# Even two-bank split of the token axis in the q, k, u and GLU products, merged PSUM evacuations, and a later GLU weight load

A Trainium2 kernel in raw Bass, reviewed for correctness before it was run.

## The reference

~~~python
import math
import jax, jax.numpy as jnp
from jax import lax
import numpy as np
D_MODEL = 1024
BATCH = 1
SEQ = 512
DEPTH = 1
DEC_BATCH = 8
DEC_SEQ = 8
PAST_LEN = 2048
PAGE_SIZE = 128
ATT_WIDTH = D_MODEL // 2
SSM_WIDTH = D_MODEL - ATT_WIDTH
HEAD_DIM = 64
N_HEADS = ATT_WIDTH // HEAD_DIM
BRANCHES = ((128, 1), (512, 4), (2048, 16))
MAX_WINDOW = 2048
BLK = 128
SSM_GROUP = 16
N_SSM_GROUPS = SSM_WIDTH // SSM_GROUP
SSM_STATE = 64
DT_MIN = 0.001
DT_MAX = 0.1
PEER_HEADS = 8
N_KEYS = 128
N_EXPERTS = N_KEYS * N_KEYS
PEER_TOPK = 16
D_KEY = 256
PEER_BLOCK = 128
PLE_DIM = 256
ALPHA = (2 * DEPTH) ** 0.25
BETA = (8 * DEPTH) ** -0.25
LN_EPS = 1e-5
kernel_name = "hybrid_s5_dilated_peer_decoder_step"
def _alibi_slopes():
    return 2.0 ** (-8.0 * jnp.arange(1, N_HEADS + 1, dtype=jnp.float32) / N_HEADS)
def _layer_norm(x, g, b):
    xf = x.astype(jnp.float32)
    mu = jnp.mean(xf, -1, keepdims=True)
    var = jnp.mean(jnp.square(xf - mu), -1, keepdims=True)
    return ((xf - mu) * lax.rsqrt(var + LN_EPS)).astype(x.dtype) * g + b
def _rms_norm(x, g):
    xf = x.astype(jnp.float32)
    return (xf * lax.rsqrt(jnp.mean(xf * xf, -1, keepdims=True) + LN_EPS)).astype(x.dtype) * g
def _in_proj(x, w_in, b_in):
    B, T, _ = x.shape
    proj = x @ w_in + b_in
    q, k, v, u = jnp.split(proj, [ATT_WIDTH, 2 * ATT_WIDTH, 3 * ATT_WIDTH], axis=-1)
    heads = lambda t: t.reshape(B, T, N_HEADS, HEAD_DIM)
    return heads(q), heads(k), heads(v), u.reshape(B, T, N_SSM_GROUPS, SSM_GROUP)
def _dilated_branch_prompt(q, k, v, window, dilation, slopes):
    B, S, H, E = q.shape
    L = S // dilation
    steps = window // dilation
    nb = -(-L // BLK)
    Lp = nb * BLK
    def to_sub(t):
        t = t.reshape(B, L, dilation, H, E).transpose(0, 2, 1, 3, 4)
        t = jnp.pad(t, ((0, 0), (0, 0), (0, Lp - L), (0, 0), (0, 0)))
        return t.reshape(B, dilation, nb, BLK, H, E)
    def with_prev(t):
        prev = jnp.pad(t[:, :, :-1], ((0, 0), (0, 0), (1, 0), (0, 0), (0, 0), (0, 0)))
        return jnp.concatenate([prev, t], axis=3)
    qs = to_sub(q)
    kk = with_prev(to_sub(k))
    vv = with_prev(to_sub(v))
    s = jnp.einsum('bdnqhe,bdnkhe->bdnhqk', qs, kk).astype(jnp.float32) * (E ** -0.5)
    qi = jnp.arange(BLK)[:, None]
    kj = jnp.arange(2 * BLK)[None, :]
    delta = qi - kj + BLK
    jglob = jnp.arange(nb)[:, None, None] * BLK - BLK + kj[None]
    valid = (delta >= 0) & (delta <= steps) & (jglob >= 0)
    bias = -slopes[:, None, None] * (dilation * delta).astype(jnp.float32)
    s = jnp.where(valid[None, None, :, None], s + bias[None, None, None], -jnp.inf)
    lse = jax.nn.logsumexp(s, axis=-1)
    p = jnp.exp(s - lse[..., None])
    o = jnp.einsum('bdnhqk,bdnkhe->bdnqhe', p.astype(vv.dtype), vv)
    o = o.reshape(B, dilation, Lp, H, E)[:, :, :L].transpose(0, 2, 1, 3, 4).reshape(B, S, H, E)
    lse = lse.transpose(0, 1, 2, 4, 3).reshape(B, dilation, Lp, H)[:, :, :L]
    lse = lse.transpose(0, 2, 1, 3).reshape(B, S, H)
    return o, lse
def _dilated_branch_sample(q, kc, vc, window, dilation, slopes):
    B, T, H, E = q.shape
    W = kc.shape[1] - T
    steps = window // dilation
    m = jnp.arange(steps + 1)
    rows = W + jnp.arange(T)[:, None] - dilation * m[None, :]
    valid = rows >= 0
    rows = jnp.maximum(rows, 0)
    kg = jnp.take(kc, rows, axis=1)
    vg = jnp.take(vc, rows, axis=1)
    s = jnp.einsum('bthe,btmhe->bhtm', q, kg).astype(jnp.float32) * (E ** -0.5)
    bias = -slopes[:, None, None] * (dilation * m).astype(jnp.float32)[None, None, :]
    s = jnp.where(valid[None, None], s + bias, -jnp.inf)
    lse = jax.nn.logsumexp(s, axis=-1)
    p = jnp.exp(s - lse[..., None])
    o = jnp.einsum('bhtm,btmhe->bthe', p.astype(vg.dtype), vg)
    return o, lse.transpose(0, 2, 1)
def _merge_branches(outs, lses):
    w = jax.nn.softmax(jnp.stack(lses, 0), axis=0)
    return jnp.einsum('rbth,rbthe->bthe', w.astype(outs[0].dtype), jnp.stack(outs, 0))
def _attn_prompt(q, k, v):
    slopes = _alibi_slopes()
    outs, lses = [], []
    for window, dilation in BRANCHES:
        o, l = _dilated_branch_prompt(q, k, v, window, dilation, slopes)
        outs.append(o)
        lses.append(l)
    return _merge_branches(outs, lses)
def _attn_sample(q, kc, vc):
    slopes = _alibi_slopes()
    outs, lses = [], []
    for window, dilation in BRANCHES:
        o, l = _dilated_branch_sample(q, kc, vc, window, dilation, slopes)
        outs.append(o)
        lses.append(l)
    return _merge_branches(outs, lses)
def _ssm(u, h0_re, h0_im, lam_re, lam_im, log_dt, b_re, b_im, c_re, c_im, d_skip):
    f32 = jnp.float32
    dt = jnp.exp(log_dt.astype(f32))[:, None]
    lr, li = lam_re.astype(f32), lam_im.astype(f32)
    mag = jnp.exp(lr * dt)
    a_re = mag * jnp.cos(li * dt)
    a_im = mag * jnp.sin(li * dt)
    den = lr * lr + li * li
    nr = a_re - 1.0
    z_re = (nr * lr + a_im * li) / den
    z_im = (a_im * lr - nr * li) / den
    uf = u.astype(f32)
    bu_re = jnp.einsum('btgp,gnp->btgn', uf, b_re.astype(f32))
    bu_im = jnp.einsum('btgp,gnp->btgn', uf, b_im.astype(f32))
    x_re = z_re * bu_re - z_im * bu_im
    x_im = z_re * bu_im + z_im * bu_re
    h0r, h0i = h0_re.astype(f32), h0_im.astype(f32)
    x_re = x_re.at[:, 0].add(a_re * h0r - a_im * h0i)
    x_im = x_im.at[:, 0].add(a_re * h0i + a_im * h0r)
    def combine(e1, e2):
        a1r, a1i, b1r, b1i = e1
        a2r, a2i, b2r, b2i = e2
        return (a2r * a1r - a2i * a1i, a2r * a1i + a2i * a1r,
                a2r * b1r - a2i * b1i + b2r, a2r * b1i + a2i * b1r + b2i)
    elems = (jnp.broadcast_to(a_re, x_re.shape), jnp.broadcast_to(a_im, x_re.shape), x_re, x_im)
    _, _, h_re, h_im = lax.associative_scan(combine, elems, axis=1)
    y = (jnp.einsum('btgn,gpn->btgp', h_re, c_re.astype(f32))
         - jnp.einsum('btgn,gpn->btgp', h_im, c_im.astype(f32))
         + d_skip.astype(f32) * uf)
    return y, h_re[:, -1], h_im[:, -1]
def _peer(h, w_pq, sub_keys1, sub_keys2, peer_u, peer_v):
    B, T, D = h.shape
    x = h.reshape(B * T, D)
    n = x.shape[0]
    nblk = -(-n // PEER_BLOCK)
    x = jnp.pad(x, ((0, nblk * PEER_BLOCK - n), (0, 0))).reshape(nblk, PEER_BLOCK, D)
    def block(xb):
        q = (xb @ w_pq).reshape(PEER_BLOCK, PEER_HEADS, 2, D_KEY // 2)
        s1 = jnp.einsum('thk,nk->thn', q[:, :, 0], sub_keys1).astype(jnp.float32)
        s2 = jnp.einsum('thk,nk->thn', q[:, :, 1], sub_keys2).astype(jnp.float32)
        v1, i1 = lax.top_k(s1, PEER_TOPK)
        v2, i2 = lax.top_k(s2, PEER_TOPK)
        cand = (v1[..., :, None] + v2[..., None, :]).reshape(PEER_BLOCK, PEER_HEADS, PEER_TOPK * PEER_TOPK)
        sc, ci = lax.top_k(cand, PEER_TOPK)
        e = (jnp.take_along_axis(i1, ci // PEER_TOPK, -1) * N_KEYS
             + jnp.take_along_axis(i2, ci % PEER_TOPK, -1))
        g = jax.nn.softmax(sc, axis=-1)
        u = peer_u[e]
        v = peer_v[e]
        a = jax.nn.gelu(jnp.einsum('td,thkd->thk', xb, u).astype(jnp.float32))
        return jnp.einsum('thk,thkd->td', (g * a).astype(v.dtype), v)
    out = lax.map(block, x)
    return out.reshape(-1, D)[:n].reshape(B, T, D)
def _layer_tail(x, att, ssm_y, p, w_glu, b_glu, g_att_out, g_ssm_out, w_out, b_out,
                ln1_g, ln1_b, w_pq, sub_keys1, sub_keys2, peer_u, peer_v,
                w_ple, w_ple_gate, ln2_g, ln2_b):
    B, T, _ = x.shape
    z = jax.nn.gelu(ssm_y.reshape(B, T, SSM_WIDTH)).astype(x.dtype)
    ssm_out = z * jax.nn.sigmoid(z @ w_glu + b_glu)
    mixed = jnp.concatenate([_rms_norm(att.reshape(B, T, ATT_WIDTH), g_att_out),
                             _rms_norm(ssm_out, g_ssm_out)], axis=-1)
    h = _layer_norm(ALPHA * x + mixed @ w_out + b_out, ln1_g, ln1_b)
    ple = jax.nn.sigmoid(h @ w_ple_gate) * (p @ w_ple)
    ffn = _peer(h, w_pq, sub_keys1, sub_keys2, peer_u, peer_v)
    return _layer_norm(ALPHA * h + ffn + ple, ln2_g, ln2_b)
def setup_inputs(seed: int = 0) -> dict:
    key = jax.random.key(seed)
    ks = jax.random.split(key, 36)
    f32 = jnp.float32
    nrm = lambda i, shape, scale=1.0: scale * jax.random.normal(ks[i], shape, f32)
    w_buf = min(MAX_WINDOW, PAST_LEN)
    L = DEPTH
    col_scale = jnp.concatenate([jnp.ones((2 * ATT_WIDTH,), f32), jnp.full((ATT_WIDTH,), BETA, f32),
                                 jnp.ones((SSM_WIDTH,), f32)])
    return {
        "x_prompt": nrm(0, (BATCH, SEQ, D_MODEL)),
        "x_sample": nrm(1, (DEC_BATCH, DEC_SEQ, D_MODEL)),
        "cache_k": nrm(2, (L, DEC_BATCH, w_buf, N_HEADS, HEAD_DIM)),
        "cache_v": nrm(3, (L, DEC_BATCH, w_buf, N_HEADS, HEAD_DIM), BETA),
        "state_ssm_re": nrm(4, (L, DEC_BATCH, N_SSM_GROUPS, SSM_STATE), 0.5),
        "state_ssm_im": nrm(5, (L, DEC_BATCH, N_SSM_GROUPS, SSM_STATE), 0.5),
        "p_prompt": nrm(6, (L, BATCH, SEQ, PLE_DIM)),
        "p_sample": nrm(7, (L, DEC_BATCH, DEC_SEQ, PLE_DIM)),
        "w_in": nrm(8, (L, D_MODEL, 3 * ATT_WIDTH + SSM_WIDTH), D_MODEL ** -0.5) * col_scale,
        "b_in": nrm(9, (L, 3 * ATT_WIDTH + SSM_WIDTH), 0.02),
        "lam_re": -0.5 + nrm(10, (L, N_SSM_GROUPS, SSM_STATE), 0.01),
        "lam_im": jnp.pi * jnp.arange(SSM_STATE, dtype=f32) + nrm(11, (L, N_SSM_GROUPS, SSM_STATE), 0.01),
        "log_dt": jax.random.uniform(ks[12], (L, N_SSM_GROUPS), f32, math.log(DT_MIN), math.log(DT_MAX)),
        "ssm_b_re": nrm(13, (L, N_SSM_GROUPS, SSM_STATE, SSM_GROUP), (2 * SSM_GROUP) ** -0.5),
        "ssm_b_im": nrm(14, (L, N_SSM_GROUPS, SSM_STATE, SSM_GROUP), (2 * SSM_GROUP) ** -0.5),
        "ssm_c_re": nrm(15, (L, N_SSM_GROUPS, SSM_GROUP, SSM_STATE), (2 * SSM_STATE) ** -0.5),
        "ssm_c_im": nrm(16, (L, N_SSM_GROUPS, SSM_GROUP, SSM_STATE), (2 * SSM_STATE) ** -0.5),
        "ssm_d": nrm(17, (L, N_SSM_GROUPS, SSM_GROUP)),
        "w_glu": nrm(18, (L, SSM_WIDTH, SSM_WIDTH), SSM_WIDTH ** -0.5),
        "b_glu": nrm(19, (L, SSM_WIDTH), 0.02),
        "g_att_out": 1.0 + nrm(20, (L, ATT_WIDTH), 0.02),
        "g_ssm_out": 1.0 + nrm(21, (L, SSM_WIDTH), 0.02),
        "w_out": nrm(22, (L, D_MODEL, D_MODEL), BETA * D_MODEL ** -0.5),
        "b_out": nrm(23, (L, D_MODEL), 0.02),
        "ln1_g": 1.0 + nrm(24, (L, D_MODEL), 0.02),
        "ln1_b": nrm(25, (L, D_MODEL), 0.02),
        "w_pq": nrm(26, (L, D_MODEL, PEER_HEADS * D_KEY), D_MODEL ** -0.5),
        "sub_keys1": nrm(27, (L, N_KEYS, D_KEY // 2), (D_KEY // 2) ** -0.5),
        "sub_keys2": nrm(28, (L, N_KEYS, D_KEY // 2), (D_KEY // 2) ** -0.5),
        "peer_u": nrm(29, (L, N_EXPERTS, D_MODEL), D_MODEL ** -0.5),
        "peer_v": nrm(30, (L, N_EXPERTS, D_MODEL), BETA),
        "w_ple": nrm(31, (L, PLE_DIM, D_MODEL), PLE_DIM ** -0.5),
        "w_ple_gate": nrm(32, (L, D_MODEL, D_MODEL), D_MODEL ** -0.5),
        "ln2_g": 1.0 + nrm(33, (L, D_MODEL), 0.02),
        "ln2_b": nrm(34, (L, D_MODEL), 0.02),
    }
def reference(x_prompt, x_sample, cache_k, cache_v, state_ssm_re, state_ssm_im, p_prompt, p_sample,
              w_in, b_in, lam_re, lam_im, log_dt, ssm_b_re, ssm_b_im, ssm_c_re, ssm_c_im, ssm_d,
              w_glu, b_glu, g_att_out, g_ssm_out, w_out, b_out, ln1_g, ln1_b,
              w_pq, sub_keys1, sub_keys2, peer_u, peer_v, w_ple, w_ple_gate, ln2_g, ln2_b):
    yp, ys = x_prompt, x_sample
    w_keep = min(MAX_WINDOW, x_prompt.shape[1])
    kp_l, vp_l, srp_l, sip_l, ks_l, vs_l, srs_l, sis_l = [], [], [], [], [], [], [], []
    for i in range(DEPTH):
        ssm_params = (lam_re[i], lam_im[i], log_dt[i], ssm_b_re[i], ssm_b_im[i],
                      ssm_c_re[i], ssm_c_im[i], ssm_d[i])
        tail_params = (w_glu[i], b_glu[i], g_att_out[i], g_ssm_out[i], w_out[i], b_out[i],
                       ln1_g[i], ln1_b[i], w_pq[i], sub_keys1[i], sub_keys2[i], peer_u[i], peer_v[i],
                       w_ple[i], w_ple_gate[i], ln2_g[i], ln2_b[i])
        q, k, v, u = _in_proj(yp, w_in[i], b_in[i])
        att = _attn_prompt(q, k, v)
        h0 = jnp.zeros((yp.shape[0], N_SSM_GROUPS, SSM_STATE), jnp.float32)
        sy, hr, hi = _ssm(u, h0, h0, *ssm_params)
        kp_l.append(k[:, -w_keep:])
        vp_l.append(v[:, -w_keep:])
        srp_l.append(hr)
        sip_l.append(hi)
        yp = _layer_tail(yp, att, sy, p_prompt[i], *tail_params)
        q, k, v, u = _in_proj(ys, w_in[i], b_in[i])
        kc = jnp.concatenate([cache_k[i].astype(k.dtype), k], axis=1)
        vc = jnp.concatenate([cache_v[i].astype(v.dtype), v], axis=1)
        att = _attn_sample(q, kc, vc)
        sy, hr, hi = _ssm(u, state_ssm_re[i], state_ssm_im[i], *ssm_params)
        ks_l.append(k)
        vs_l.append(v)
        srs_l.append(hr)
        sis_l.append(hi)
        ys = _layer_tail(ys, att, sy, p_sample[i], *tail_params)
    return (yp, ys, jnp.stack(kp_l), jnp.stack(vp_l), jnp.stack(srp_l), jnp.stack(sip_l),
            jnp.stack(ks_l), jnp.stack(vs_l), jnp.stack(srs_l), jnp.stack(sis_l))
_drawn_inputs = setup_inputs
def setup_inputs(seed=0):
    import zlib
    import numpy as np
    out = dict(_drawn_inputs(seed))
    spreads = {}
    factors = {'lam_re': 4.061,
     'b_glu': 4.82,
     'g_att_out': 2.884,
     'g_ssm_out': 2.812,
     'ln2_g': 2.831,
     'ln2_b': 2.852}
    for name, (base, spread) in spreads.items():
        noise = np.random.default_rng([zlib.crc32(name.encode()), seed]).standard_normal(out[name].shape)
        drawn = base * np.exp(spread * noise) if base else spread * noise
        out[name] = __import__('jax').numpy.asarray(drawn.astype(out[name].dtype))
    for name, factor in factors.items():
        out[name] = (out[name] * factor).astype(out[name].dtype)
    return out
~~~

## The kernel before

This version passed the check below.

Parts that the change does not touch are left out, as marked.

~~~python
from contextlib import ExitStack
import numpy as np
import concourse.bass as bass
from concourse import mybir
F32 = mybir.dt.float32
U32 = mybir.dt.uint32
ALU = mybir.AluOpType
ACT = mybir.ActivationFunctionType
AX = mybir.AxisListType
P = 128
D = 1024
DC = D // P
AW = 512
CT = AW // P
NH, HD = 8, 64
SEQ, NB, NT = 512, 8, 8
ST = NB * NT
TOK = SEQ + ST
QB = SEQ // P
BLOCKS = QB + 1
PAST = 2048
BRANCHES = ((128, 1), (512, 4), (2048, 16))
NG, GC, NS = 32, 16, 64
SJ = NG * NS // P
COLD = (PAST - 512) // 2
NK = COLD + 512
KT = NK // P
SK = NK + ST
PLE = 256
PH, PK = 8, 16
EXP = PH * PK
NKEY = 128
ALPHA = 2.0 ** 0.25
EPS = 1e-5
RING = 8
HALF = RING // 2
PAIR = 2
STEPS = QB * EXP + EXP // 2
TWO_PI = 2.0 * np.pi
TP_HI = 6.28125
TP_LO = TWO_PI - TP_HI
ROUND = 1.5 * 2.0 ** 23
NEG = -3.0e38
def column(i, at, n):
    return slice(i * RING + at, i * RING + at + n) if isinstance(i, int) else bass.ds(i * RING + at, n)
def block_of(half_turn):
    return half_turn * HALF // EXP
def turns(engine, h0, h1, half_turn):
    if h0 % 2 and h0 < h1:
        half_turn(h0 // 2, 1)
        h0 += 1
    if h1 - h0 >= 4:
        with engine.Fori(h0 // 2, h1 // 2) as i:
            for x in range(2):
                half_turn(i, x)
        h0 = h1 // 2 * 2
    for h in range(h0, h1):
        half_turn(h // 2, h % 2)
def tokens_of(b):
    return b * P, (P if b < QB else ST)
def k_turn(b):
    return 2 * b - (b > 0)
def v_turn(b):
    return 2 * b + 2 - (b == NB - 1)
CACHE_TURNS = sorted([("k", b) for b in range(NB)] + [("v", b) for b in range(NB)],
                     key=lambda x: k_turn(x[1]) if x[0] == "k" else v_turn(x[1]))
PART_SLOT = [3, 0, 1, 2]
OUT_BANK = [0, 4, 4, 0, 4]
GLU_BEFORE = {NB - 3: 0, NB - 2: 2}
GLU_AFTER = {NB - 3: 1, NB - 2: 3}
SSM_OUT_AT = NB - 4
def order_of_work():
# ... lines 73 to 100 left out
    def gate(b):
# ... lines 102 to 104 left out
        for half in range(2):
            order.append(("gate", b, half))
            experts(1)
            order.append(("gate_out", b, half))
            experts(2 if b < 2 else 3)
    for b in range(3):
        gate(b)
# ... lines 112 to 118 left out
ORDER = order_of_work()
def build(nc, A):
    ctx = ExitStack()
    with ctx:
        def sb(name, shape, dt=F32):
            return ctx.enter_context(nc.sbuf_tensor(name, shape, dt))
        def sem(name):
            return ctx.enter_context(nc.semaphore(name))
        W = sb("W", [P, 4, 4096])
        R = sb("R", [P, 16384])
        E = sb("E", [P, 19456])
# ... lines 130 to 225 left out
        bank = ctx.enter_context(nc.psum_tensor("bank", [P, 8, 512], F32))
# ... lines 227 to 239 left out
        proj_full = sem("proj_full")
        q_done, k_done, v_done, u_done = (sem(n) for n in ("q_done", "k_done", "v_done", "u_done"))
        dve_chain, act_chain, pool_chain = sem("dve_chain"), sem("act_chain"), sem("pool_chain")
        trig_arg, trig_done, exp_done = sem("trig_arg"), sem("trig_done"), sem("exp_done")
# ... lines 244 to 272 left out
        PROJ = ([("q", c) for c in range(CT)] + [("k", c) for c in range(CT)]
                + [("v", b) for b in range(BLOCKS)] + [("u", c) for c in range(CT)])
        UNITS = [(qb, h) for qb in range(QB) for h in range(NH)]
        block = ctx.enter_context(nc.Block())
        @block.sync
        def _(sp):
            def load(dst, src, s):
                sp.dma_start(dst, src).then_inc(s, 16)
            def columns(w, c0, c1):
                return w.rearrange("p (c n) -> p c n", c=DC)[:, :, c0:c1]
            load(columns(W[:, PART_SLOT[0], :], 0, P), columns(A["w_in"][0], 0, P), in_w_first)
            load(xT, A["xT"], in_x)
            load(lam[:, :, :], A["lam"], in_lam)
            load(cols[:, :], A["cols"], in_cols)
            load(columns(W[:, PART_SLOT[0], :], P, 512), columns(A["w_in"][0], P, 512), in_w[0])
            load(W[:, PART_SLOT[1], :], A["w_in"][1], in_w[1])
# ... lines 289 to 297 left out
            sp.wait_ge(proj_full, CT)
            load(Bt, A["Bt"], in_Bt)
            sp.wait_ge(v_done, BLOCKS)
            for b in range(BLOCKS):
                t0, n = tokens_of(b)
                sp.dma_start(A["v_out"][t0:t0 + n, :], vS[0:n, b, :]).then_inc(kv_left, 16)
            sp.wait_ge(k_done, CT)
            sp.dma_start(A["k_out"], kT).then_inc(kv_left, 16)
            sp.wait_ge(proj_full, len(PROJ))
            load(sbias[0:ST], A["sbias"], in_sb)
            sp.wait_ge(sc_biased, len(UNITS))
            for n, (kind, b) in enumerate(CACHE_TURNS):
                if n == 1:
                    sp.wait_ge(y_used, 4 * QB)
                if n >= 3:
                    what, b0 = CACHE_TURNS[n - 3]
                    sp.wait_ge(ss_full if what == "k" else so_full, b0 + 1)
                if kind == "k":
                    load(kcS[n % 3], A["kc"][b][:, :, 0:NK], in_cache[n % 3])
                else:
                    load(vcS[n % 3], A["vc"][b][:, 0:KT, :], in_cache[n % 3])
                if n == 2:
                    sp.wait_ge(sbu_full, 2)
                    load(glu, A["glu"], in_glu)
            sp.wait_ge(glu_full, CT)
            load(W[:, 3, :], A["w_pq"][0], in_pq[0])
            sp.wait_ge(ss_full, NB)
            load(wout[0], A["w_out"][0].rearrange("p (c n) -> p c n", c=DC), in_out[0])
            sp.wait_ge(so_full, NB - 1)
            load(wout[1], A["w_out"][1].rearrange("p (c n) -> p c n", c=DC), in_out[1])
            sp.wait_ge(kv_left, 16 * (BLOCKS + 1))
            sp.wait_ge(qblk_set, 1)
            sp.wait_ge(sy_used, 1)
            for b in range(BLOCKS):
                t0, n = tokens_of(b)
                load(hS[0:n, b, :], A["x_rows"][t0:t0 + n, :], in_xr)
            load(keysT, A["keysT"], in_keys)
            sp.wait_ge(so_full, NB)
            load(rows1, A["rows1"], in_rows1)
            load(W[:, 0, :], A["w_pq"][1], in_pq[1])
            sp.wait_ge(so_turned, NB)
            load(W[:, 1, :], A["w_pq"][2], in_pq[2])
            sp.wait_ge(sq_full, 1)
# ... lines 341 to 365 left out
        def _(pool):
# ... lines 367 to 390 left out
            for t in range(NT):
                pr = h0[:, 0, :, :] if t == 0 else vr[:, :, :, t - 1]
                pi = h0[:, 1, :, :] if t == 0 else vi[:, :, :, t - 1]
                tt(u1[:, 0], pr, wide(0, NB), ALU.mult)
                tt(u1[:, 1], pi, wide(1, NB), ALU.mult)
# ... lines 396 to 411 left out
                        pool.indirect_dma_start(
                            ring[r], None, A["uv"],
                            bass.IndirectOffsetOnAxis(ap=stage[:, half, s:s + 1], axis=0),
                        ).then_inc(landed[r], 16)
        @block.tensor
        def _(pe):
            mm = nc.tensor.matmul
            pe.wait_ge(in_x, 16)
            def wait_used(n):
                kind, c = PROJ[n]
                pe.wait_ge({"q": q_done, "k": k_done, "v": v_done, "u": u_done}[kind], c + 1)
            for n, (kind, c) in enumerate(PROJ):
                part = "qkvu".index(kind)
                if n == 0:
                    pe.wait_ge(in_w_first, 16)
                elif n == 1:
                    pe.wait_ge(in_w[0], 16)
                elif c == 0:
                    pe.wait_ge(in_w[part], 16)
                if n >= 2:
                    wait_used(n - 2)
                a, s = bank[:, 2 * (n % 2), :], bank[:, 2 * (n % 2) + 1, 0:ST]
                w = W[:, PART_SLOT[part], :].rearrange("p (c n) -> p c n", c=DC)
                if kind == "v":
                    t0, m = tokens_of(c)
                    for k in range(DC):
                        last = mm(a[0:m], xT[:, k, t0:t0 + m], w[:, k, :], start=(k == 0), stop=(k == DC - 1))
                else:
                    for k in range(DC):
                        mm(a, w[:, k, c * P:c * P + P], xT[:, k, 0:SEQ], start=(k == 0), stop=(k == DC - 1))
                    for k in range(DC):
                        last = mm(s, w[:, k, c * P:c * P + P], xT[:, k, SEQ:TOK], start=(k == 0), stop=(k == DC - 1))
                last.then_inc(proj_full, 1)
            def scores(i):
                qb, h = UNITS[i]
                p0, c = 64 * (h % 2), h // 2
                if i >= 2:
                    pe.wait_ge(sc_biased, i - 1)
                mm(bank[:, i % 2, 0:P * (qb + 1)], qT[p0:p0 + 64, c, qb * P:qb * P + P],
                   kT[p0:p0 + 64, c, 0:P * (qb + 1)], start=True, stop=True).then_inc(sc_full, 1)
            def turn_probs(i):
                qb, _ = UNITS[i]
                pe.wait_ge(p_ready, i + 1)
                if i >= 2:
                    pe.wait_ge(pt_ready, i - 1)
                for k in range(qb + 1):
                    last = nc.tensor.transpose(bank[:, 2 + i % 2, k * P:k * P + P],
                                               pbuf[:, i % 2, k * P:k * P + P], ident[:, :])
                last.then_inc(p_turned, 1)
            def values(i):
                qb, h = UNITS[i]
                pe.wait_ge(pt_ready, i + 1)
                if i >= 1:
                    pe.wait_ge(o_normed, i)
                o = bank[:, 4, 0:HD]
                for k in range(qb + 1):
                    last = mm(o, ptS[:, i % 2, k * P:k * P + P], vS[:, k, h * HD:h * HD + HD],
                              start=(k == 0), stop=(k == qb))
                last.then_inc(o_full, 1)
# ... lines 471 to 477 left out
            def ssm_in(n):
# ... lines 479 to 481 left out
                for x in range(2):
                    for j in range(4):
                        last = mm(bank[:, 6 + x, j * P:j * P + P], Bt[:, 4 * q + j, x, :],
                                  uT[:, q, b * P:b * P + P], start=True, stop=True)
                last.then_inc(bu_full, 1)
            def ssm_out(n):
# ... lines 488 to 493 left out
                for j in range(4):
                    for x in range(2):
                        last = mm(bank[32 * j:32 * j + 32, 5, 0:P], Csc[:, 4 * q + j, x, :],
                                  hh[n % 2][x][:, j, :], start=(x == 0), stop=(x == 1),
                                  skip_group_check=True)
                last.then_inc(y_full, 1)
            pe.wait_ge(q_done, CT)
            pe.wait_ge(k_done, CT)
            pe.wait_ge(v_done, BLOCKS)
            pe.wait_ge(u_done, CT)
            pe.wait_ge(in_const, 16 * 3)
            pe.wait_ge(in_Bt, 16)
# ... lines 506 to 520 left out
            def s_ssm_in(x):
                if x == 0:
                    pe.wait_ge(y_used, 4 * QB)
                else:
                    pe.wait_ge(sbu_used, 1)
                for j in range(SJ):
                    last = mm(bankf[:, 6 * 512 + j * ST:6 * 512 + (j + 1) * ST], Bt[:, j, x, :],
                              uT[:, j // 4, SEQ:TOK], start=True, stop=True)
                last.then_inc(sbu_full, 1)
            def s_scores(b):
# ... lines 531 to 535 left out
                for n0 in range(0, NK, 512):
                    n1 = min(n0 + 512, NK)
                    for c in range(CT):
                        mm(bankf[0:ST, n0:n1], qblk[:, b, c, :], keys[:, c, n0:n1],
                           start=(c == 0), stop=(c == CT - 1))
                for c in range(CT):
                    last = mm(bankf[0:ST, NK:SK], qblk[:, b, c, :], kT[:, c, SEQ:TOK],
                              start=(c == 0), stop=(c == CT - 1))
                last.then_inc(ss_full, 1)
            def s_turn(b):
# ... lines 546 to 548 left out
                for k in range(KT + 1):
                    m = P if k < KT else ST
                    last = nc.tensor.transpose(bankf[0:m, 3 * 512 + k * ST:3 * 512 + (k + 1) * ST],
                                               pbuf[0:ST, b % 2, k * P:k * P + m], ident[0:ST, 0:ST])
                last.then_inc(sp_turned, 1)
            def s_values(b):
# ... lines 555 to 560 left out
                for c in range(CT):
                    o = bank[32 * c:32 * c + 16, 5, 0:P]
                    for k in range(KT + 1):
                        pt = ptS[:, b % 2, k * ST + 16 * c:k * ST + 16 * c + 16]
                        if k < KT:
                            mm(o, pt, rows[:, k, c * P:c * P + P], start=(k == 0), stop=False, skip_group_check=True)
                        else:
                            last = mm(o, pt[0:ST], vS[0:ST, QB, c * P:c * P + P], start=False, stop=True,
                                      skip_group_check=True)
                last.then_inc(so_full, 1)
            def s_turn_out(b):
                pe.wait_ge(so_copied, b + 1)
                nc.tensor.transpose(bank[:, 5, P:2 * P], oS, ident[:, :]).then_inc(so_turned, 1)
            def s_ssm_out():
                pe.wait_ge(sx_ready, 1)
                pe.wait_ge(sbu_used, 2)
                for j in range(SJ):
                    p0 = 32 * (j % 4)
                    for x in range(2):
                        last = mm(bank[p0:p0 + 32, 6, (j // 4) * ST:(j // 4 + 1) * ST], Craw[:, j, x, :],
                                  xs[x][:, j, :], start=(x == 0), stop=(x == 1), skip_group_check=True)
                last.then_inc(sy_full, 1)
            def glu_tile(c):
                if c == 0:
                    pe.wait_ge(in_glu, 16)
                    pe.wait_ge(z_ready, 1)
                else:
                    pe.wait_ge(sig_ready, c)
                for k in range(CT):
                    mm(bank[:, 7, :], glu[:, k, c * P:c * P + P], zT[:, k, 0:SEQ],
                       start=(k == 0), stop=(k == CT - 1))
                for k in range(CT):
                    last = mm(bank[:, 6, 256:256 + ST], glu[:, k, c * P:c * P + P], zT[:, k, SEQ:TOK],
                              start=(k == 0), stop=(k == CT - 1))
                last.then_inc(glu_full, 1)
            s_ssm_in(0)
            pe.wait_ge(qblk_set, 1)
            pe.wait_ge(sc_biased, len(UNITS))
            pe.wait_ge(pt_ready, len(UNITS))
            s_scores(0)
            s_ssm_in(1)
            for b in range(NB):
                s_turn(b)
                if b >= 1:
                    s_turn_out(b - 1)
                if b + 1 < NB:
                    s_scores(b + 1)
                if b == SSM_OUT_AT:
                    s_ssm_out()
                if b in GLU_BEFORE:
                    glu_tile(GLU_BEFORE[b])
                s_values(b)
                if b in GLU_AFTER:
                    glu_tile(GLU_AFTER[b])
            s_turn_out(NB - 1)
            pe.wait_ge(mixed, CT)
            pe.wait_ge(ones_set, 1)
            for b in range(BLOCKS):
                t0, m = tokens_of(b)
                for c in range(CT):
                    mm(bank[0:m, 7, b:b + 1], sq[:, c, t0:t0 + m], ones[:, 0:1], start=(c == 0), stop=(c == CT - 1))
            def project(b):
                t0, m = tokens_of(b)
                for half in range(2):
                    if b == 0:
                        pe.wait_ge(in_out[half], 16)
                    for part in range(2):
                        for k in range(CT):
                            last = mm(bank[0:m, OUT_BANK[b] + 2 * part + half, :],
                                      mixT[:, CT * part + k, t0:t0 + m], wout[half][:, CT * part + k, :],
                                      start=(k == 0), stop=(k == CT - 1))
                last.then_inc(out_full, 1)
            def turn_h(b, n):
# ... lines 634 to 637 left out
                if 1 <= n <= BLOCKS:
                    pe.wait_ge(pq_ready, 4 * n)
                    pe.wait_ge(s_ready, 4 * n)
                for c in range(DC):
                    last = nc.tensor.transpose(bank[:, c // 4, (c % 4) * P:(c % 4) * P + m],
                                               hS[0:m, b, c * P:c * P + P], ident[0:m, 0:m])
                last.then_inc(ht_full, 1)
            def gate_turn(b):
                if b == 0:
                    pe.wait_ge(in_gate, 16 * 4)
                else:
                    pe.wait_ge(gate_used, 2 * b)
                turn_h(b, BLOCKS + b)
            def gate(b, half):
# ... lines 652 to 654 left out
                for k in range(2):
                    mm(bank[0:m, to + 1, :], pT[:, k, t0:t0 + m], ple[:, k, half * 512:half * 512 + 512],
                       start=(k == 0), stop=(k == 1))
                w = W[:, half, :].rearrange("p (c n) -> p c n", c=DC)
                for k in range(DC):
                    last = mm(bank[0:m, to, :], hT[:, k, 0:m], w[:, k, :], start=(k == 0), stop=(k == DC - 1))
                last.then_inc(gate_full, 1)
            def turn(b):
# ... lines 663 to 678 left out
            def match(b, c):
# ... lines 680 to 684 left out
                for j in range(4):
                    last = mm(bank[0:m, (3, 1)[c % 2], j * P:j * P + P], qpT[:, c % 2, j * P:j * P + m],
                              keysT[:, j % 2, :], start=True, stop=True)
                last.then_inc(s_full, 1)
            def experts(h0, h1):
# ... lines 690 to 692 left out
                if h0 * HALF == b * EXP:
                    if b >= 2:
                        pe.wait_ge(acc_used, b - 1)
                    for half in range(2):
                        mm(acc[:, half * 512:half * 512 + 512], alpha_id[0:m, 0:m],
                           hS[0:m, b, half * 512:half * 512 + 512], start=True, stop=False, skip_group_check=True)
                def half_turn(i, x):
                    for r in range(HALF * x, HALF * x + HALF):
                        pe.wait_ge(diagonal, i * RING + (r + 1))
                        for half in range(2):
                            last = mm(acc[:, half * 512:half * 512 + 512], diag[:, r, 0:m],
                                      ring[r][:, D + half * 512:D + half * 512 + 512],
                                      start=False, stop=True, skip_group_check=True)
# ... lines 706 to 711 left out
            for c in range(CT):
                last = mm(bank[0:ST, 7, 8:9], asc[:, c, :], ones[:, 0:1], start=(c == 0), stop=(c == CT - 1))
            last.then_inc(sq_full, 1)
            pe.wait_ge(ssq_ready, 1)
# ... lines 716 to 741 left out
                if what in parts:
                    parts[what](*at)
        @block.scalar
        def _(act):
            f = nc.scalar.activation
            n_link = [0]
            def link(ins):
                n_link[0] += 1
                ins.then_inc(act_chain, 1)
                act.wait_ge(act_chain, n_link[0])
            act.wait_ge(in_lam, 16)
            f(sm[:, 2, :], lam[:, 2, :], ACT.Exp).then_inc(exp_done, 1)
            act.wait_ge(ssm_exp_in, 1)
            f(sm[:, 3, :], sm[:, 4, :], ACT.Exp).then_inc(exp_done, 1)
            act.wait_ge(trig_arg, 1)
            f(sm[:, 7:9, :], sm[:, 5:7, :], ACT.Sin).then_inc(trig_done, 1)
            act.wait_ge(in_cols, 16)
            for n, (kind, c) in enumerate(PROJ):
                if kind in "ku":
                    act.wait_ge(proj_full, n + 1)
                    dst, col = (kT, 4 + c) if kind == "k" else (uT, 8 + c)
                    f(dst[:, c, 0:SEQ], bank[:, 2 * (n % 2), :], ACT.Identity, bias=cols[:, col:col + 1])
                    f(dst[:, c, SEQ:TOK], bank[:, 2 * (n % 2) + 1, 0:ST], ACT.Identity,
                      bias=cols[:, col:col + 1]).then_inc(k_done if kind == "k" else u_done, 1)
            act.wait_ge(q_done, CT)
            act.wait_ge(qblk_zero, 1)
            for c in range(CT):
                for e in range(2):
                    last = nc.scalar.copy(
                        qblk[64 * e:64 * e + 64, :, c, (2 * c + e) * NT:(2 * c + e + 1) * NT],
                        qT[64 * e:64 * e + 64, c, SEQ:TOK].rearrange("p (b t) -> p b t", t=NT))
            last.then_inc(qblk_set, 1)
            def exps(i):
                qb, _ = UNITS[i]
                n = P * (qb + 1)
                act.wait_ge(sc_biased, i + 1)
                f(pbuf[:, i % 2, 0:n], pbuf[:, i % 2, 0:n], ACT.Exp, bias=small[:, i % 2:i % 2 + 1],
                  accum_out=small[:, 4 + i % 4:5 + i % 4]).then_inc(p_ready, 1)
            def copy_pt(i):
                qb, _ = UNITS[i]
                n = P * (qb + 1)
                act.wait_ge(p_turned, i + 1)
                if i >= 2:
                    act.wait_ge(o_full, i - 1)
                nc.scalar.copy(ptS[:, i % 2, 0:n], bank[:, 2 + i % 2, 0:n]).then_inc(pt_ready, 1)
            def norm_out(i):
# ... lines 788 to 790 left out
                if h == 0 and qb >= 2:
                    act.wait_ge(at_done, qb - 1)
                f(atok[:, qb % 2, h * HD:h * HD + HD], bank[:, 4, 0:HD], ACT.Copy,
                  scale=small[:, 12 + i % 4:13 + i % 4]).then_inc(o_normed, 1)
            def att_out(qb):
# ... lines 796 to 801 left out
                for c in range(CT):
                    last = f(mixT[:, c, qb * P:qb * P + P], bank[:, 5, c * P:c * P + P], ACT.Copy,
                             scale=cols[:, 16 + c:17 + c])
                last.then_inc(at_done, 1)
            for i in range(len(UNITS) + 2):
# ... lines 807 to 818 left out
            def s_exp(b):
                act.wait_ge(ss_biased, b + 1)
                f(pbuf[0:ST, b % 2, :], pbuf[0:ST, b % 2, :], ACT.Exp, bias=small[0:ST, b % 2:b % 2 + 1],
                  accum_out=small[0:ST, 4 + b % 2:5 + b % 2]).then_inc(sp_exp, 1)
            def s_copy(b):
                act.wait_ge(sp_turned, b + 1)
                if b >= 2:
                    act.wait_ge(so_full, b - 1)
                nc.scalar.copy(ptS[:, b % 2, 0:KT * ST], bankf[:, 3 * 512:3 * 512 + KT * ST])
                nc.scalar.copy(ptS[0:ST, b % 2, KT * ST:(KT + 1) * ST],
                               bankf[0:ST, 3 * 512 + KT * ST:3 * 512 + (KT + 1) * ST]).then_inc(spt_ready, 1)
            def s_copy_out(b):
                act.wait_ge(so_full, b + 1)
                if b == 0:
                    act.wait_ge(os_zero, 1)
                else:
                    act.wait_ge(so_turned, b)
                for c in range(CT):
                    last = nc.scalar.copy(oS[32 * c:32 * c + 16], bank[32 * c:32 * c + 16, 5, 0:P])
                last.then_inc(so_copied, 1)
            def z_gelu():
                act.wait_ge(sy_used, 1)
                z = zT.rearrange("p a b -> p (a b)")
                f(z, z, ACT.Gelu_apprx_tanh).then_inc(z_ready, 1)
            def glu_gate(c):
                act.wait_ge(glu_full, c + 1)
                if c >= 2:
                    act.wait_ge(mixed, c - 1)
                f(sg[c % 2][:, 0:SEQ], bank[:, 7, :], ACT.Sigmoid, bias=cols[:, 12 + c:13 + c])
                f(sg[c % 2][:, SEQ:TOK], bank[:, 6, 256:256 + ST], ACT.Sigmoid,
                  bias=cols[:, 12 + c:13 + c]).then_inc(sig_ready, 1)
            s_exp(0)
            for b in range(NB):
                if b >= 1:
                    s_copy_out(b - 1)
                s_copy(b)
                if b - 1 in GLU_AFTER:
                    glu_gate(GLU_AFTER[b - 1])
                if b + 1 < NB:
                    s_exp(b + 1)
                if b == SSM_OUT_AT:
                    z_gelu()
                if b in GLU_BEFORE:
                    glu_gate(GLU_BEFORE[b])
            s_copy_out(NB - 1)
            def copy_ht(b, n):
                _, m = tokens_of(b)
                act.wait_ge(ht_full, n + 1)
                if 1 <= n <= BLOCKS:
                    act.wait_ge(pq_full, 4 * n)
                elif n > BLOCKS:
# ... lines 870 to 874 left out
            def gate_out(b, half):
                _, m = tokens_of(b)
                act.wait_ge(gate_full, 2 * b + half + 1)
                if 2 * b + half >= 1:
                    act.wait_ge(gate_used, 2 * b + half)
                f(sgm[0:m], bank[0:m, 2 - 2 * half, :], ACT.Sigmoid).then_inc(gate_sig, 1)
            def turn(b):
                copy_ht(b, b)
            def ask_out(b, c):
# ... lines 884 to 888 left out
                src = bank[:, (2, 0)[c % 2], :].rearrange("p (a t) -> p a t", t=P)
                dst = qpT[:, c % 2, :].rearrange("p (a t) -> p a t", t=P)
                nc.scalar.copy(dst[:, :, 0:m], src[:, :, 0:m]).then_inc(pq_ready, 1)
            def match_out(b, c):
                _, m = tokens_of(b)
# ... lines 894 to 905 left out
            def experts(h0, h1):
                b = block_of(h0)
                _, m = tokens_of(b)
                sel = ident if b < QB else fold
                if (h1 + 1) * HALF < QB * EXP:
                    act.wait_ge(picked, (h1 + 1) * HALF // (2 * PK) + 1)
                else:
                    act.wait_ge(picked, 4 * BLOCKS)
                    act.wait_ge(packed, 32)
# ... lines 915 to 959 left out
        def _(dve):
            tt = nc.vector.tensor_tensor
            tsc = nc.vector.tensor_scalar
            stt = nc.vector.scalar_tensor_tensor
            n_link = [0]
# ... lines 965 to 977 left out
            link(tt(sm[:, 5, :], lam[:, 1, :], sm[:, 2, :], ALU.mult))
            link(tsc(sm[:, 6, :], sm[:, 5, :], float(np.pi / 2), None, ALU.add))
            th, kk = sm[:, 5:7, :], sm[:, 18:20, :]
            link(tsc(kk, th, float(1 / TWO_PI), ROUND, ALU.mult, ALU.add))
            link(tsc(kk, kk, ROUND, None, ALU.subtract))
            link(stt(th, kk, -TP_HI, th, ALU.mult, ALU.add))
            link(stt(th, kk, -float(TP_LO), th, ALU.mult, ALU.add))
            tsc(th, th, -3.1415925, 3.1415925, ALU.max, ALU.min).then_inc(trig_arg, 1)
            dve.wait_ge(trig_done, 1)
            dve.wait_ge(exp_done, 2)
            tt(sm[:, 0, :], sm[:, 3, :], sm[:, 8, :], ALU.mult)
            link(tt(sm[:, 1, :], sm[:, 3, :], sm[:, 7, :], ALU.mult))
            tt(sm[:, 18, :], lam[:, 0, :], lam[:, 0, :], ALU.mult)
            tt(sm[:, 19, :], lam[:, 1, :], lam[:, 1, :], ALU.mult)
            link(tsc(sm[:, 9, :], sm[:, 0, :], -1.0, None, ALU.add))
            link(tt(sm[:, 18, :], sm[:, 18, :], sm[:, 19, :], ALU.add))
            link(nc.vector.reciprocal(sm[:, 12, :], sm[:, 18, :]))
            tt(sm[:, 10, :], sm[:, 9, :], lam[:, 0, :], ALU.mult)
            tt(sm[:, 11, :], sm[:, 1, :], lam[:, 0, :], ALU.mult)
            tt(sm[:, 18, :], sm[:, 1, :], lam[:, 1, :], ALU.mult)
            link(tt(sm[:, 19, :], sm[:, 9, :], lam[:, 1, :], ALU.mult))
            tt(sm[:, 10, :], sm[:, 10, :], sm[:, 18, :], ALU.add)
            link(tt(sm[:, 11, :], sm[:, 11, :], sm[:, 19, :], ALU.subtract))
            tt(sm[:, 10, :], sm[:, 10, :], sm[:, 12, :], ALU.mult)
            link(tt(sm[:, 11, :], sm[:, 11, :], sm[:, 12, :], ALU.mult))
            def wide(k, n):
                return sm[:, k, :].unsqueeze(2).broadcast_to([P, SJ, n])
            def q_done_job(c):
                n = PROJ.index(("q", c))
                dve.wait_ge(proj_full, n + 1)
                tsc(qT[:, c, 0:SEQ], bank[:, 2 * (n % 2), :], cols[:, c:c + 1], HD ** -0.5, ALU.add, ALU.mult)
                tsc(qT[:, c, SEQ:TOK], bank[:, 2 * (n % 2) + 1, 0:ST], cols[:, c:c + 1], HD ** -0.5,
                    ALU.add, ALU.mult).then_inc(q_done, 1)
            dve.wait_ge(in_cols, 16)
            for c in range(CT):
                q_done_job(c)
            dve.wait_ge(in_ssm, 16 * 2)
            c4 = [w[:, 0:512].rearrange("p (a b) -> p a b", b=32) for w in wt]
            tt(c4[0], Craw[:, :, 0, :], wide(10, 32), ALU.mult)
            tt(c4[1], Craw[:, :, 1, :], wide(11, 32), ALU.mult)
            tt(c4[2], Craw[:, :, 0, :], wide(11, 32), ALU.mult)
            link(tt(c4[3], Craw[:, :, 1, :], wide(10, 32), ALU.mult))
            tt(Csc[:, :, 0, :], c4[0], c4[1], ALU.subtract)
            link(tt(c4[2], c4[2], c4[3], ALU.add))
            tsc(Csc[:, :, 1, :], c4[2], -1.0, None, ALU.mult)
            link(tsc(Craw[:, :, 1, :], Craw[:, :, 1, :], -1.0, None, ALU.mult))
            nc.vector.memset(tc[:, :, 0:1], 1.0)
            nc.vector.memset(ts[:, :, 0:1], 0.0)
            nc.vector.tensor_copy(sm[:, 12, :], sm[:, 8, :])
            nc.vector.tensor_copy(tm, wide(3, P))
            link(nc.vector.tensor_copy(sm[:, 13, :], sm[:, 7, :]))
            nc.vector.memset(tm[:, :, 0:1], 0.0)
            def v_done_job(b):
                _, m = tokens_of(b)
# ... lines 1032 to 1036 left out
            while n < P:
# ... lines 1038 to 1047 left out
                tt(sm[:, 12, :], sm[:, 18, :], sm[:, 19, :], ALU.subtract)
                link(tsc(sm[:, 13, :], sm[:, 9, :], 2.0, None, ALU.mult))
                n *= 2
            nc.vector.memset(small[:, :], 0.0)
# ... lines 1052 to 1055 left out
            def add_bias(i):
# ... lines 1057 to 1061 left out
                link(nc.vector.tensor_tensor_reduce(
                    pbuf[:, i % 2, 0:m], bank[:, i % 2, 0:m], pbias[:, h, SEQ - m:SEQ], 1.0, NEG,
                    ALU.add, ALU.max, small[:, 2 + i % 2:3 + i % 2]))
                tsc(small[:, i % 2:i % 2 + 1], small[:, 2 + i % 2:3 + i % 2], -1.0, None, ALU.mult).then_inc(sc_biased, 1)
            def invert(i):
                dve.wait_ge(p_ready, i + 1)
# ... lines 1068 to 1133 left out
            dve.wait_ge(in_pb, 16)
            dve.wait_ge(u_done, CT)
            for i in range(len(UNITS) + 2):
                if i < len(UNITS):
# ... lines 1138 to 1150 left out
            def s_bias(b):
# ... lines 1152 to 1160 left out
                link(tt(small[0:ST, 8:9], small[0:ST, 8:9], small[0:ST, 9:10], ALU.max))
                tsc(small[0:ST, b % 2:b % 2 + 1], small[0:ST, 8:9], -1.0, None, ALU.mult).then_inc(ss_biased, 1)
            def s_norm(b):
                dve.wait_ge(sp_exp, b + 1)
                link(nc.vector.reciprocal(small[0:ST, 12:13], small[0:ST, 4 + b % 2:5 + b % 2]))
                tsc(pbuf[0:ST, b % 2, :], pbuf[0:ST, b % 2, :], small[0:ST, 12:13], None, ALU.mult).then_inc(sp_ready, 1)
            def s_out(b):
                dve.wait_ge(so_turned, b + 1)
# ... lines 1169 to 1180 left out
            def glu_product(c):
                dve.wait_ge(sig_ready, c + 1)
                link(tt(sg[c % 2], sg[c % 2], zT[:, c, :], ALU.mult))
                tt(sq[:, c, :], sg[c % 2], sg[c % 2], ALU.mult)
                tsc(mixT[:, CT + c, :], sg[c % 2], cols[:, 20 + c:21 + c], None, ALU.mult).then_inc(mixed, 1)
            dve.wait_ge(in_sb, 16)
            s_bias(0)
# ... lines 1188 to 1201 left out
            dve.wait_ge(so_used, NB)
            tt(asc, mixT[:, 0:CT, SEQ:TOK], mixT[:, 0:CT, SEQ:TOK], ALU.mult).then_inc(asc_ready, 1)
            dve.wait_ge(asc_ready, 1)
            for c in range(CT):
# ... lines 1206 to 1210 left out
            link(nc.vector.tensor_copy(ssq[0:ST, 0, QB:BLOCKS], bank[0:ST, 7, 8:9]))
            tsc(ssq[:, :, :], ssq[:, :, :], 1.0 / AW, EPS, ALU.mult, ALU.add).then_inc(ssq_ready, 1)
            dve.wait_ge(rms_root, 1)
            link(nc.vector.reciprocal(ssq[:, :, :], ssq[:, :, :]))
# ... lines 1215 to 1271 left out
            def residual(b):
# ... lines 1273 to 1283 left out
                link(nc.vector.bn_aggr(mv[0:m, b, :], stats[0:m, :]))
                tsc(rstd[:, b:b + 1], mv[:, b, 1:2], EPS, None, ALU.add).then_inc(var_ready, 1)
            def normal(b):
                _, m = tokens_of(b)
# ... lines 1288 to 1295 left out
            for b in range(BLOCKS):
                residual(b)
                normal(b)
                if b == 1:
# ... lines 1300 to 1302 left out
                    resolve(0, 0)
            tsc(alpha_id, ident[:, :], ALPHA, None, ALU.mult).then_inc(alpha_set, 1)
            def experts(h0, h1):
                b = block_of(h0)
# ... lines 1307 to 1323 left out
            def sum_of(b):
                _, m = tokens_of(b)
                dve.wait_ge(slot_free, RING + (EXP * (b + 1) if b < QB else STEPS))
                return bankf[0:m, (4 + 2 * (b % 2)) * 512:(6 + 2 * (b % 2)) * 512]
            def put_by(b):
                nc.vector.tensor_copy(keep, sum_of(b)).then_inc(acc_used, 1)
                dve.wait_ge(acc_used, b + 1)
            def finish(b):
# ... lines 1332 to 1343 left out
                link(nc.vector.bn_aggr(lnrow[0:m, 0:2], stats[0:m, :]))
                tsc(lnrow[:, 1:2], lnrow[:, 1:2], EPS, None, ALU.add).then_inc(y_var, 1)
                dve.wait_ge(y_root, b + 1)
                link(nc.vector.reciprocal(lnrow[:, 3:4], lnrow[:, 2:3]))
# ... lines 1348 to 1372 left out
def layouts(i):
# ... lines 1374 to 1427 left out
    a["fold"] = np.tile(np.eye(ST, dtype=np.float32), (2, 1))
    a["iota"] = spread(np.arange(PK, dtype=np.float32))
    return {k: np.ascontiguousarray(v) for k, v in a.items()}
def kernel(**inputs):
# ... lines 1432 to 1435 left out
    A = {n: nc.dram_tensor("d_" + n, v.shape, mybir.dt.from_np(v.dtype), kind="ExternalInput").ap() for n, v in arrays.items()}
    made = {"y": (TOK, D), "k_out": (P, CT, TOK), "v_out": (TOK, AW), "stp_out": (P, 2, SJ), "sts_out": (P, 2, SJ, NB)}
    for n, shape in made.items():
        A[n] = nc.dram_tensor("d_" + n, shape, F32, kind="ExternalOutput").ap()
# ... lines 1440 to 1452 left out
~~~

## The change

The q, k, u and GLU matmuls used to cut their 576 token columns into 512 and 64, which cost a short matmul and a second small evacuation per tile. The change cuts them into two halves of 288 columns in two neighbouring PSUM banks, so that a single ScalarE or VectorE instruction evacuates both through a `[P, 2, 288]` view. The GLU weight load also moves from the third to the sixth cache turn, so that the next key and value caches (k2, v1 and k3) are not queued behind it.

~~~diff
--- before.py
+++ after.py
@@ -38,8 +38,9 @@
 STEPS = QB * EXP + EXP // 2
 TWO_PI = 2.0 * np.pi
 TP_HI = 6.28125
 TP_LO = TWO_PI - TP_HI
+WIDE = TOK // 2
 ROUND = 1.5 * 2.0 ** 23
 NEG = -3.0e38
 def column(i, at, n):
     return slice(i * RING + at, i * RING + at + n) if isinstance(i, int) else bass.ds(i * RING + at, n)
@@ -315,9 +316,9 @@
                 if kind == "k":
                     load(kcS[n % 3], A["kc"][b][:, :, 0:NK], in_cache[n % 3])
                 else:
                     load(vcS[n % 3], A["vc"][b][:, 0:KT, :], in_cache[n % 3])
-                if n == 2:
+                if n == 5:
                     sp.wait_ge(sbu_full, 2)
                     load(glu, A["glu"], in_glu)
             sp.wait_ge(glu_full, CT)
             load(W[:, 3, :], A["w_pq"][0], in_pq[0])
@@ -429,19 +430,19 @@
                 elif c == 0:
                     pe.wait_ge(in_w[part], 16)
                 if n >= 2:
                     wait_used(n - 2)
-                a, s = bank[:, 2 * (n % 2), :], bank[:, 2 * (n % 2) + 1, 0:ST]
+                a = bank[:, 2 * (n % 2), :]
                 w = W[:, PART_SLOT[part], :].rearrange("p (c n) -> p c n", c=DC)
                 if kind == "v":
                     t0, m = tokens_of(c)
                     for k in range(DC):
                         last = mm(a[0:m], xT[:, k, t0:t0 + m], w[:, k, :], start=(k == 0), stop=(k == DC - 1))
                 else:
-                    for k in range(DC):
-                        mm(a, w[:, k, c * P:c * P + P], xT[:, k, 0:SEQ], start=(k == 0), stop=(k == DC - 1))
-                    for k in range(DC):
-                        last = mm(s, w[:, k, c * P:c * P + P], xT[:, k, SEQ:TOK], start=(k == 0), stop=(k == DC - 1))
+                    for x in range(2):
+                        for k in range(DC):
+                            last = mm(bank[:, 2 * (n % 2) + x, 0:WIDE], w[:, k, c * P:c * P + P],
+                                      xT[:, k, x * WIDE:(x + 1) * WIDE], start=(k == 0), stop=(k == DC - 1))
                 last.then_inc(proj_full, 1)
             def scores(i):
                 qb, h = UNITS[i]
                 p0, c = 64 * (h % 2), h // 2
@@ -585,14 +586,12 @@
                     pe.wait_ge(in_glu, 16)
                     pe.wait_ge(z_ready, 1)
                 else:
                     pe.wait_ge(sig_ready, c)
-                for k in range(CT):
-                    mm(bank[:, 7, :], glu[:, k, c * P:c * P + P], zT[:, k, 0:SEQ],
-                       start=(k == 0), stop=(k == CT - 1))
-                for k in range(CT):
-                    last = mm(bank[:, 6, 256:256 + ST], glu[:, k, c * P:c * P + P], zT[:, k, SEQ:TOK],
-                              start=(k == 0), stop=(k == CT - 1))
+                for x in range(2):
+                    for k in range(CT):
+                        last = mm(bank[:, 6 + x, 0:WIDE], glu[:, k, c * P:c * P + P],
+                                  zT[:, k, x * WIDE:(x + 1) * WIDE], start=(k == 0), stop=(k == CT - 1))
                 last.then_inc(glu_full, 1)
             s_ssm_in(0)
             pe.wait_ge(qblk_set, 1)
             pe.wait_ge(sc_biased, len(UNITS))
@@ -759,11 +758,10 @@
             for n, (kind, c) in enumerate(PROJ):
                 if kind in "ku":
                     act.wait_ge(proj_full, n + 1)
                     dst, col = (kT, 4 + c) if kind == "k" else (uT, 8 + c)
-                    f(dst[:, c, 0:SEQ], bank[:, 2 * (n % 2), :], ACT.Identity, bias=cols[:, col:col + 1])
-                    f(dst[:, c, SEQ:TOK], bank[:, 2 * (n % 2) + 1, 0:ST], ACT.Identity,
-                      bias=cols[:, col:col + 1]).then_inc(k_done if kind == "k" else u_done, 1)
+                    f(dst[:, c, :].rearrange("p (x t) -> p x t", x=2), bank[:, 2 * (n % 2):2 * (n % 2) + 2, 0:WIDE],
+                      ACT.Identity, bias=cols[:, col:col + 1]).then_inc(k_done if kind == "k" else u_done, 1)
             act.wait_ge(q_done, CT)
             act.wait_ge(qblk_zero, 1)
             for c in range(CT):
                 for e in range(2):
@@ -843,10 +841,9 @@
             def glu_gate(c):
                 act.wait_ge(glu_full, c + 1)
                 if c >= 2:
                     act.wait_ge(mixed, c - 1)
-                f(sg[c % 2][:, 0:SEQ], bank[:, 7, :], ACT.Sigmoid, bias=cols[:, 12 + c:13 + c])
-                f(sg[c % 2][:, SEQ:TOK], bank[:, 6, 256:256 + ST], ACT.Sigmoid,
+                f(sg[c % 2].rearrange("p (x t) -> p x t", x=2), bank[:, 6:8, 0:WIDE], ACT.Sigmoid,
                   bias=cols[:, 12 + c:13 + c]).then_inc(sig_ready, 1)
             s_exp(0)
             for b in range(NB):
                 if b >= 1:
@@ -1004,11 +1001,10 @@
                 return sm[:, k, :].unsqueeze(2).broadcast_to([P, SJ, n])
             def q_done_job(c):
                 n = PROJ.index(("q", c))
                 dve.wait_ge(proj_full, n + 1)
-                tsc(qT[:, c, 0:SEQ], bank[:, 2 * (n % 2), :], cols[:, c:c + 1], HD ** -0.5, ALU.add, ALU.mult)
-                tsc(qT[:, c, SEQ:TOK], bank[:, 2 * (n % 2) + 1, 0:ST], cols[:, c:c + 1], HD ** -0.5,
-                    ALU.add, ALU.mult).then_inc(q_done, 1)
+                tsc(qT[:, c, :].rearrange("p (x t) -> p x t", x=2), bank[:, 2 * (n % 2):2 * (n % 2) + 2, 0:WIDE],
+                    cols[:, c:c + 1], HD ** -0.5, ALU.add, ALU.mult).then_inc(q_done, 1)
             dve.wait_ge(in_cols, 16)
             for c in range(CT):
                 q_done_job(c)
             dve.wait_ge(in_ssm, 16 * 2)
~~~

## The check

The check is the build for the chip, then a run in the instruction-level simulator with its race detector on. The run must end, and the outputs must be finite and agree with the reference within bounds. The ways it can end:

A. it passes
B. a data race: two accesses to the same memory (SBUF, PSUM or DRAM) that nothing orders, a PSUM bank conflict among them
C. a semaphore race: a wait that different increments can meet, or an increment or clear that is not ordered with a wait and can change what the wait sees
D. deadlock or hang: instructions wait on each other for ever, whether the build finds the cycle, the simulator stops, or the run times out
E. NaN or inf turns up in an output or on the way
F. wrong values: finite, but they differ from the reference by more than the check allows
G. a read of memory that was never written or still holds another tile's data, or an access out of bounds
H. the build refuses the kernel: no space, an operand or instruction that the hardware rules do not allow, or a check of the builder such as low-precision accumulation
I. the chip stops the program with an error

## The review, before the run

**Projection banks.** `WIDE` is (512 + 64) / 2 = 288, and 288 fp32 values are 1152 bytes, inside one 2 KiB bank. Job n writes banks `2 * (n % 2)` and the next, with complete start-to-stop groups one after the other in different banks. Both moving slices, 0:288 and 288:576, lie inside `xT`, which is loaded under `in_x`. For n = 0 only weight columns 0:128 are read, and `in_w_first` covers them.

Reuse is guarded by `if n >= 2: wait_used(n - 2)`. For n = 4 (k, c = 0) that is `q_done >= 3`, so banks 0 and 1 have been read. For n = 13 (u, c = 0) it is `v_done >= 4`. Each q, k or u job still gives one increment, now on its only evacuation. The v jobs still write only `a`. After the loop PE waits for all four done counts before `scores` reuses banks 0 and 1.

**Merged evacuations.** The source `bank[:, 2 * (n % 2):2 * (n % 2) + 2, 0:WIDE]` is `[128, 2, 288]`. The destination `dst[:, c, :].rearrange("p (x t) -> p x t", x=2)` has the same shape, and x·288 + t is the token index, so order is preserved. `kT` has a TOK-wide row, since it is sent whole to `k_out`. `qT` and `uT` are sliced `SEQ:TOK` in the same way, though their allocations are out of view.

Reading two banks in one instruction is permitted: the Trainium skill's "Advanced Engine Details and Errata" says so. This kernel already does it in `bankf[:, 3 * 512:3 * 512 + KT * ST]`, which is 640 columns. Every column read was written by the job.

**GLU banks, the place of least trust.** Tile c now writes `bank[:, 6, 0:288]` and `bank[:, 7, 0:288]`. The old tail sat at columns 256:320 of bank 6, clear of the sample SSM output, which occupies columns 0:256 (j // 4 from 0 to 3, 64 each). The new range overwrites that output.

- The order is a chain: PE `sy_full`, the consumer that gives `sy_used`, ScalarE `act.wait_ge(sy_used, 1)` before the gelu, `z_ready`, then `pe.wait_ge(z_ready, 1)` in `glu_tile(0)`. The sample part of `zT` is made from that output, so it has been read by then.
- `s_ssm_out` runs at b = 4 and the first GLU tile at b = 5, so program order agrees.
- `s_ssm_in` used all of banks 6 and 7. `s_ssm_out` waits for `sbu_used` 2 before that.
- Tiles 1 to 3 wait for `sig_ready` c, which follows the one ScalarE read of both banks.
- Scores hold banks 0–2 (1344 columns), turned probabilities banks 3–4, values bank 5. None meets 6 or 7.
- The sum of squares in bank 7 waits for `mixed` CT, after the last sigmoid.
- `sg` is multiplied whole against `zT[:, c, :]`, so its width fits the split. Its reuse wait on `mixed` is unchanged.

**GLU load.** The cache order is k0, k1, v0, k2, v1, k3, and so on. At n = 5 the queue has waited for `CACHE_TURNS[2]`, which is v0, so `so_full >= 1`. `s_values(0)` does not need the GLU weights. They are first needed at b = 5, so there is no cycle. The `sbu_full` wait still precedes the load.

Loads n = 3, 4 and 5 no longer come after that wait. They reuse slots 0, 1 and 2, each filled once before the old wait. n = 3 waits for `ss_full` 1, the reader of k0. n = 4 waits for `ss_full` 2, which PE gives after `s_ssm_in(1)`. n = 5 comes later still. `in_glu` has one load and one threshold of 16. A writer of the GLU region between the old and new load times would already have damaged the earlier version.

**Numerics.** The contraction order and the fp32 accumulation of each output are the same. Bias, scale and function are unchanged. Start flags clear a bank only when no live partial sum is in it.

What remains is hidden code: the allocations of `qT` and `uT`, and the exact reader of bank 6.

Chances: A 93%, B 2.5%, C 0.5%, D 1%, E 0.5%, F 1%, G 0.5%, H 1%, I 0%.

Forecast: A

## The result

The version passed the check.

## Which parts matter

Each of these was run through the same check:

- the change without its part at lines 433 to 443 (from `a, s = bank[:, 2 * (n % 2), :], bank[:, 2 * (n % 2) + 1, 0:ST]`) of the kernel before: read memory that it had not written, or went out of bounds ("RuntimeError: Attempt to read data for psum tensor bank (id: 1) accessed memory that's partially uninitialized")
- the change without its part at lines 589 to 594 (from `for k in range(CT):`) of the kernel before: gave wrong values ("output 0 (1, 512, 1024): relative error 2.227e-01 (under 2e-2 is asked for); farthest at (0, 400, 20): 5.481463432312012 for 2.184607982635498 / output 1 (8, 8, 1024): relative error 2.348e-01 (under 2e-2 is asked for); farthest at (2, 6, 423): -4.634885787963867 for -1.7319629192352295 / output 2 (1, 1, 512, 8, 64): relative error 5.899e-07 (under 2e-2 is asked for); farthest at (0, 0, 467, 3, 26): -3.9612936973571777 for -3.961299419403076")
- the change without its part at lines 763 to 765 (from `f(dst[:, c, 0:SEQ], bank[:, 2 * (n % 2), :], ACT.Identity, bias=cols[:`) of the kernel before: read memory that it had not written, or went out of bounds ("RuntimeError: Attempt to read data for psum tensor bank (id: 1) accessed memory that's partially uninitialized")

## Why

The change holds because each writer and its reader moved to the same layout together, and the waits already in the kernel cover the new footprint. The runs with a part left out show the first point.

**Projection pair.** PE writes `bank[:, 2 * (n % 2) + x, 0:WIDE]` for x = 0 and 1, which is 288 columns in each of two banks. The readers take `bank[:, 2 * (n % 2):2 * (n % 2) + 2, 0:WIDE]`, exactly those columns. With the old matmuls and the new readers, the second bank holds only columns 0:64, so columns 64:288 are read unwritten. That run stopped on memory that was "partially uninitialized".

With the new matmuls and the old k and u readers, the first k job (n = 4) reads 512 columns of bank 0. Only 0:288 have been written there, by q jobs 0 and 2 and by job 4 itself. That run stopped with the same message. Reverting only the q evacuation should end the same way (not run).

Reuse is ordered by `if n >= 2: wait_used(n - 2)`. Each q, k and u job still increments its done semaphore once, on the single remaining evacuation, so the thresholds keep their meaning.

**GLU pair.** `bank[:, 6 + x, 0:WIDE]` is read back as `bank[:, 6:8, 0:WIDE]`, and x·288 + t is the token index on both sides. With the old GLU matmuls kept, PE puts tokens 0:512 in bank 7 and tokens 512:576 at columns 256:320 of bank 6. The new sigmoid would then take bank 6 columns 0:288 as tokens 0:288. Of these, 0:256 are the old sample SSM sums and 256:288 are GLU sums of tokens 512:544. Bank 7 would supply tokens 0:288 as tokens 288:576.

All of those columns had been written earlier, so nothing was refused. The run came out finite and wrong, with "relative error 2.227e-01" on output 0. Output 2, the prompt keys, stayed at 5.899e-07, because the GLU does not feed it.

**Overwriting the SSM output in bank 6.** The first GLU tile now covers columns 0:256, where `s_ssm_out` put its result. PE issues `s_ssm_out` at b = 4 and `glu_tile(0)` at b = 5. Before that tile it waits on `z_ready`, which ScalarE gives after `act.wait_ge(sy_used, 1)`. Tiles 1 to 3 wait for `sig_ready`, given by the one instruction that reads both banks. Had the read been split in two with the increment on the first, the next tile could have overwritten the other bank too early (not run).

**Later GLU load.** The cache turns begin k0, k1, v0, k2, v1, k3. At n = 5 the queue waits for v0 through `so_full` 1. PE gives that at b = 0, without needing the GLU weights, which it first needs at b = 5. The load still follows `sp.wait_ge(sbu_full, 2)`, so it comes after every wait that the old load came after.

The evidence does not settle which of the moved load's effects matter, since no run reverts that line alone. The allocations of `qT` and `uT` and the instruction that raises `sy_used` are in omitted lines. For those, the pass under the race detector is the support.

## On a chip

The merged evacuations rest on stepping from one PSUM bank to the next inside a single instruction. The Trainium skill's "SBUF — State Buffer" page reports this measured on trn2 for float32 reads by VectorE and ScalarE, with the second block found in the next bank of the same partition. Nothing shown says whether the wider split or the later GLU load makes the kernel faster on a chip.

## The review in hindsight

The forecast was right. The deciding step was treating GLU bank 6 as the risky place. The review saw that the new columns 0:288 cover the sample SSM output at 0:256, and closed it with the chain from `sy_full` through `sy_used` and `z_ready` to `glu_tile(0)`.

The line "Every column read was written by the job" carried the projection part, and both projection runs with a part left out failed with the error to expect where that statement stops being true. For the GLU, the statement that x·288 + t is the token index is what keeps the values right. The review proved it for the projections and only checked the sigmoid's width against `sg`. The same arithmetic holds there, so nothing was lost.

The moved load was counted with actual cache turns. The review named the hidden allocations and the hidden reader of bank 6 as what remained open. No real flaw shows.

## What to carry to other kernels

When the layout of a PSUM result changes, check every writer and reader of it as one set, column by column. A half-made change may read unwritten columns and be refused by the simulator, as in the projection runs, or read stale but written columns and give finite wrong values, as in the GLU run. Where the new footprint touches a bank that an earlier result used, find the wait that proves the earlier result was read.
